# A change to a kernel

A Trainium2 kernel in raw Bass. Each change is traced through the code before it is run; then its result is given, and at the end why.

## The inputs

From the reference program:

~~~python
D_MODEL = 1024
BATCH = 1
SEQ = 1024
DEPTH = 2
GRID_W = 64
CTX_LEN = 256
HEAD_DIM = 64
ROPE_THETA = 10000.0
EPS = 1e-6
Q_BLOCK = 128
NEG_INF = -1e30
ATTN_SCALE = HEAD_DIM ** -0.5
A_HEADS = 8
A_KV_HEADS = 2
B_HEADS = 8
B_KV_HEADS = 2
B_WINDOW = 128
C_WIDTH = 512
C_CONV = 31
D_HEADS = 8
NA_KH = 8
NA_KW = 16
A_Q = A_HEADS * HEAD_DIM
A_KV = A_KV_HEADS * HEAD_DIM
B_Q = B_HEADS * HEAD_DIM
B_KV = B_KV_HEADS * HEAD_DIM
D_W = D_HEADS * HEAD_DIM
EVEN_WIDTHS = (A_Q, A_KV, A_KV, A_Q, B_Q, B_KV, B_KV, B_Q)
ODD_WIDTHS = (C_WIDTH, C_WIDTH, C_WIDTH, D_W, D_W, D_W, D_W)
EVEN_IN = sum(EVEN_WIDTHS)
ODD_IN = sum(ODD_WIDTHS)
EVEN_MIX = A_Q + B_Q
ODD_MIX = C_WIDTH + D_W
DEPTH_2 = 1
CHUNK = 64
N_MIXERS = 4
GLA_HEADS = 4
GLA_DK = (D_MODEL // 2) // GLA_HEADS
GLA_DV = D_MODEL // GLA_HEADS
GLA_GATE_RANK = 16
GLA_TAU = 16.0
GLA_IN = 2 * GLA_HEADS * GLA_DK + 2 * GLA_HEADS * GLA_DV + GLA_GATE_RANK
POOL_WINDOWS = (2, 4, 8, 16)
POOL_GROUPS = len(POOL_WINDOWS)
def setup_inputs(seed=0):
    out = dict(first_inputs(seed))
    for name, value in second_inputs(seed + 1).items():
        if name != "x":
            out[name + "_2"] = value
    return out
def setup_inputs(seed=0):
    import zlib
    import numpy as np
    out = dict(_drawn_inputs(seed))
    spreads = {}
    factors = {'mod_b': 3.976,
     'norm_g': 5.072,
     'a_q_gain': 8.0,
     'a_k_gain': 8.0,
     'b_sink': 8.0,
     'c_dw_b': 8.0,
     'c_ln_g': 7.54,
     'c_ln_b': 8.0,
     'd_rpb': 8.0,
     'ffn_norm_w_2': 4.266,
     'final_norm_w_2': 2.838,
     'gla_norm_w_2': 4.95,
     'ffn_conv_b_2': 4.321}
    for name, (base, spread) in spreads.items():
        noise = np.random.default_rng([zlib.crc32(name.encode()), seed]).standard_normal(out[name].shape)
        drawn = base * np.exp(spread * noise) if base else spread * noise
        out[name] = __import__('jax').numpy.asarray(drawn.astype(out[name].dtype))
    for name, factor in factors.items():
        out[name] = (out[name] * factor).astype(out[name].dtype)
    return out
~~~

## The kernel

This version passes the check below. Parts that the changes do not touch are left out, as marked.

~~~python
from contextlib import ExitStack
import concourse.bass as bass
from concourse import mybir
from concourse.alu_op_type import AluOpType as ALU
ACT = mybir.ActivationFunctionType
F32 = mybir.dt.float32
AX_X = mybir.AxisListType.X
P = 128
LAT, CTX, D = 1024, 256, 1024
TOK = LAT + CTX
KT = D // P
BANK = 512
SLOT = 3 * BANK
HEADS, DH, QT = 8, 64, LAT // P
EPS = 1e-6
WSLOTS = 4
UP_T, DOWN_K = 44, 22
GH, GDV, CHUNK, NCH = 4, 256, 64, LAT // 64
CONV = 31
PAD = CONV // 2
GRID = 64
D_LOCAL = 10 * GRID
D_BASE = [min(max(2 * j - 4, 0), 6) for j in range(QT)]
D_CLASS = [0, 1, 2, 2, 2, 2, 3, 4]
# ... lines 25 to 27 left out
GBASE, NW = {}, 0
for _n, _c in STREAM:
    GBASE[_n] = NW
# ... lines 31 to 75 left out
TILES = product_tiles()
TINDEX = {key: t for t, key in enumerate(TILES)}
def attention_plan(units, heads_per_group):
    n = len(units)
    groups = n // heads_per_group
    steps, tg = [], 0
    for s in range(n + 6):
        st = {"S": s if s < n else None, "T": [], "PV": s - 3 if 0 <= s - 3 < n else None,
              "NORM": None, "OT": None, "X": s - 1 if 0 <= s - 1 < n else None}
        u = s - 2
        if 0 <= u < n:
            nt = units[u]["nt"]
# ... lines 88 to 90 left out
        v = s - 4
        if 0 <= v < n and v % heads_per_group == heads_per_group - 1:
            st["NORM"] = v // heads_per_group
            st["OT"] = (tg, v // heads_per_group)
            tg += 1
# ... lines 96 to 101 stand in the diff
            return ctx.enter_context(nc.sbuf_tensor(name, shape, F32))
        def sem(name):
            return ctx.enter_context(nc.semaphore(name))
        XL = sb("x_lat", [P, KT, LAT])
        XC = sb("x_ctx", [P, KT * CTX])
        XCv = XC[:, :].rearrange("p (k n) -> p k n", k=KT)
        CST = sb("consts", [P, 3 * P])
        IDENT, ONES, BONES = CST[:, 0:P], CST[:, P:2 * P], CST[:, 2 * P:3 * P]
        V = sb("vectors", [P, NV])
        SC = sb("silu_c", [P, KT, 2])
# ... lines 112 to 122 stand in the diff
        def area(off, *shape):
            n = 1
            for x in shape:
                n *= x
            assert off + n <= ARENA, (off, n)
            v = A[:, off:off + n]
            if len(shape) == 2:
                v = v.rearrange("p (a b) -> p a b", a=shape[0])
            return v
        def vcol(name, i=0, n=1):
            return V[:, VOFF[name] + i:VOFF[name] + i + n]
        W = area(0, WSLOTS, KT * P).rearrange("p s (k m) -> p s k m", k=KT)
        H = area(4096, KT, TOK)
        QK = area(14336, 5, TOK)
        VE = area(20736, TOK // P, P)
        G = area(22016, KT, TOK)
        ROPE = area(32256, 2, LAT)
        SCR = 34304
# ... lines 141 to 148 left out
        DG = area(36984, 4, LAT)
# ... lines 150 to 175 left out
        w_in = [sem(f"weights_in_slot{i}") for i in range(WSLOTS)]
        w_mod = sem("mod_weights_used")
        ps_ready = sem("product_ready")
        ps_free = [sem(f"product_slot{i}_free") for i in range(2)]
        dve_done = sem("dve_step")
        act_done = sem("act_step")
        pool_done = sem("pool_step")
# ... lines 183 to 187 left out
        bmask_in = sem("band_mask_in")
        dmask_in = [sem(f"grid_mask_in{i}") for i in range(2)]
        bias_in = [[sem(f"bias_rows_in{i}_heads{2 * q}_{2 * q + 1}") for q in range(4)] for i in range(2)]
        bias_ready = sem("bias_ready")
        down_in = [sem(f"down_weights_in{i}") for i in range(2)]
        silu_c = sem("silu_c_ready")
# ... lines 194 to 200 stand in the diff
        sq_ready = sem("squares_ready")
        sq_used = sem("squares_summed")
        ms_ready = sem("mean_square_ready")
        sd_ready = sem("root_ready")
        hn = sem("normed_ready")
        h_ready = sem("h_ready")
        qk_done = sem("qk_ready")
# ... lines 208 to 238 left out
        def tile(ph, kind, i=0):
# ... lines 240 to 254 left out
            b += n
        ms_order = [("n0", 1), ("evA", 5), ("n1", 1), ("ln", 1), ("n2", 1), ("n3", 1), ("glaN", 4), ("n4", 1), ("n5", 1)]
        MS_BASE, b = {}, 0
        for name, n in ms_order:
# ... lines 259 to 297 stand in the diff
            b0 = D_BASE[qt] * GRID
            half = slice(64 * (h % 2), 64 * (h % 2) + 64)
            u = {"h": h, "q": QP[:, h % QP_N, :]}
            u["pad"] = (QP[half, h % QP_N, :], DQ[half, h // 2, qt * P:(qt + 1) * P])
            u["chunks"] = [(0, DK[:, h // 2, b0:b0 + 512], 512), (512, DK[:, h // 2, b0 + 512:b0 + 640], 128),
                           (640, DK[:, h // 2, LAT:TOK], CTX)]
            u["span"] = (0, D_LOCAL + CTX)
            u["v"] = [DV[:, i, h * 64:(h + 1) * 64] for i in list(range(b0 // P, b0 // P + 5)) + [QT, QT + 1]]
            u["nt"] = 7
# ... lines 307 to 334 stand in the diff
        def mod_rows(m, n=1):
            q, r = divmod(m, 4)
            b = (TB if q == 3 else tile("mod0", "mod")[1] + q * BANK) + r * P
            return ps[0:2, b:b + n * P]
        def tbank(at, tg):
            return at["tb"][tg % len(at["tb"])]
# ... lines 341 to 370 left out
        def _(sp):
            for dst, src in ((V[:, :], vec), (CST[:, :], consts)):
                sp.dma_start(dst, src).then_inc(first_loads, 16)
            def load_weight(g):
                if g >= WSLOTS:
                    s, v = weights_done(g - WSLOTS)
                    sp.wait_ge(s, v)
                sp.dma_start(A[:, (g % WSLOTS) * 1024:(g % WSLOTS + 1) * 1024], wall[g]).then_inc(w_in[g % WSLOTS], 16)
            for k in range(0, KT, 2):
                sp.dma_start(XL[:, k:k + 2, :], xl_in[:, k:k + 2, :]).then_inc(x_in[k // 2], 16)
                sp.dma_start(XCv[:, k:k + 2, :], xc_in[:, k:k + 2, :]).then_inc(x_in[k // 2], 16)
# ... lines 382 to 390 stand in the diff
                    sp.wait_ge(gm_ready, 8)
                    sp.wait_ge(ps_ready, TINDEX[("glaO", "res", 0)] + 1)
                if m == 1:
                    sp.wait_ge(ps_ready, TINDEX[("up", "up", UP_T - 1)] + 1)
                if m >= 2:
                    sp.wait_ge(ps_ready, TINDEX[("down", "res", m - 2)] + 1)
                sp.dma_start(WD[m % 2], wdown[m].rearrange("p (k m) -> p k m", k=DOWN_K)).then_inc(down_in[m % 2], 16)
            for k in range(KT):
                sp.wait_ge(h_ready, H_READY_OUT + k + 1)
                sp.dma_start(out[:, k, :], XL[:, k, :]).then_inc(outs, 16)
            sp.wait_ge(outs, 16 * KT)
        @block.gpsimd
        def _(pool):
# ... lines 404 to 418 stand in the diff
                s = cls % 2
                qt = D_CLASS.index(cls)
                if cls >= 2:
                    last = max(i for i in range(QT) if D_CLASS[i] == cls - 2)
                    pool.wait_ge(att["D"]["maxed"], (last + 1) * HEADS)
                masks = XC[:, s * D_LOCAL:(s + 1) * D_LOCAL]
                pool.dma_start(masks, dmask[cls]).then_inc(dmask_in[s], 16)
                if cls == 0:
                    pool.wait_ge(table_in, 16)
                    pool.wait_ge(ps_ready, TINDEX[("od", "dg", 3)] + 1)
# ... lines 429 to 437 left out
                for q in range(4):
# ... lines 439 to 441 left out
                    for h in (2 * q, 2 * q + 1):
                        dst = BT[:, s, h * D_LOCAL:(h + 1) * D_LOCAL]
                        pool.tensor_tensor(dst, dst, masks, ALU.add).then_inc(bias_ready, 1)
            pool.wait_ge(mix_ready, 4)
            pool.memset(QP[64:128, 0::2, :], 0.0).then_inc(pads_zeroed, 1)
            pool.memset(QP[0:64, 1::2, :], 0.0).then_inc(pads_zeroed, 1)
            pool.wait_ge(pads_zeroed, 2)
            for cls in range(5):
# ... lines 450 to 456 stand in the diff
            pool.dma_start(GSMALL_2, wgate2).then_inc(small_in, 16)
        @block.tensor
        def _(pe):
            def wait_slot(t):
                if t >= 2:
                    pe.wait_ge(ps_free[t % 2], t // 2)
            def wait_weight(g):
                pe.wait_ge(w_in[g % WSLOTS], 16 * (g // WSLOTS + 1))
# ... lines 465 to 545 left out
            def attention(name, t_next):
                at = att[name]
                units = at["units"]
                for s in range(2):
                    pe.wait_ge(ps_free[s], (t_next + 1 - s) // 2)
                for st in at["plan"]:
                    def scores(i):
# ... lines 553 to 566 left out
                    def transposes(i):
                        tg, u, j, n, _ = st["T"][i]
                        if i == 0:
                            pe.wait_ge(at["exped"], u + 1)
                        tb = wait_bank(tg)
# ... lines 572 to 575 left out
                    def values(j0, j1):
                        v = st["PV"]
                        u = units[v]
                        if j0 == 0:
                            for x in tgs(at, v):
                                pe.wait_ge(*tfree(at, x[0]))
                            if v % HEADS == 0 and v:
                                pe.wait_ge(at["normed"], v // HEADS)
# ... lines 584 to 586 left out
                        if j1 == u["nt"]:
                            mm.then_inc(at["pv"], 1)
                    ns = len(units[st["S"]]["chunks"]) if st["S"] is not None else 0
                    nt = units[st["PV"]]["nt"] if st["PV"] is not None else 0
# ... lines 591 to 599 left out
                    if st["OT"]:
                        tg, g = st["OT"]
                        pe.wait_ge(at["normed"], g + 1)
                        tb = wait_bank(tg)
                        for x in range(4):
                            mm = pe.transpose(ps[:, tb + x * P:tb + (x + 1) * P], at["ON"][:, x * P:(x + 1) * P], IDENT)
# ... lines 606 to 624 stand in the diff
            norm_sums("n1")
            g0 = GBASE["od"]
            for j in range(4):
                for x, kind in enumerate(("cgl", "cv")):
                    first = j == 0 and x == 0
                    product(("od", kind, j), g0 + 2 * j + x, hrow, lat, (lambda k: (h_ready, 8 + k + 1)) if first else None)
# ... lines 631 to 719 left out
            steps = GH * NCH
            def kv(i):
# ... lines 722 to 773 left out
        def _(act):
            count = [0]
            def link(ins):
                count[0] += 1
                ins.then_inc(act_done, 1)
                act.wait_ge(act_done, count[0])
# ... lines 780 to 836 left out
            def attention(name):
                at = att[name]
                units = at["units"]
                def pad_queries(u):
                    if u >= QP_N:
                        act.wait_ge(at["scores"], u - QP_N + 1)
                    act.activation(*units[u]["pad"], ACT.Copy).then_inc(q_padded, 1)
                if name == "D":
                    act.wait_ge(pads_zeroed, 2)
                    for u in range(3):
                        pad_queries(u)
                for n_st, st in enumerate(at["plan"]):
                    if name == "D" and n_st + 3 < len(units):
                        pad_queries(n_st + 3)
                    if st["X"] is not None:
                        u = st["X"]
                        c0, c1 = units[u]["span"]
                        o = (u % 2) * SLOT
                        act.wait_ge(at["maxed"], u + 1)
                        masked = units[u]["mask"] is not None
                        if u >= 2 and not masked:
                            act.wait_ge(at["t_ready"], tgs(at, u - 2)[-1][0] + 1)
                        src = at["P"][:, u % 2, 0:c1 - c0] if masked else ps[:, o + c0:o + c1]
                        g, h = divmod(u, HEADS)
                        act.activation(at["P"][:, u % 2, 0:c1 - c0], src, ACT.Exp, bias=ST[:, g % 2, 1, h:h + 1],
                                       accum_out=ST[:, g % 2, 2, h:h + 1]).then_inc(at["exped"], 1)
                        if at["sink"] and h == HEADS - 1:
                            act.wait_ge(at["sink_in"], g + 1)
                            act.activation(ST[:, g % 2, 3, :], ST[:, g % 2, 3, :], ACT.Exp).then_inc(at["sink_out"], 1)
                    for tg, u, j, n, eng in st["T"]:
                        if eng == "act":
# ... lines 868 to 877 stand in the diff
            modulate(1, 8)
            for j in range(4):
                t, o = ready("od", "cgl", j)
                if j:
# ... lines 882 to 884 left out
                act.nop().then_inc(ps_free[t % 2], 1)
            def evac(key, dst, n, func=ACT.Copy, scale=1.0):
                t, o = ready(*key)
                act.activation(dst, ps[:, o:o + n], func, scale=scale).then_inc(ps_free[t % 2], 1)
                act.wait_ge(ps_free[t % 2], t // 2 + 1)
                act.nop().then_inc(g_ready, 1)
# ... lines 891 to 977 left out
        def _(dve):
            count = [0]
            def link(ins):
                count[0] += 1
                ins.then_inc(dve_done, 1)
                dve.wait_ge(dve_done, count[0])
# ... lines 984 to 1037 left out
            def rope(m):
                if n_rope[0]:
                    dve.wait_ge(qk_done, n_rope[0])
# ... lines 1041 to 1045 left out
                dve.tensor_tensor(x, x, SW, ALU.add).then_inc(qk_done, 1)
            def even_half(ph, first):
# ... lines 1048 to 1056 left out
                for m in range(5):
                    if first:
                        if m >= 1:
                            qknorm(m - 1)
                    else:
                        dve.wait_ge(raw_ready, m + 1)
                        rope(m)
# ... lines 1064 to 1070 stand in the diff
                for m in range(0 if first else 4):
                    dve.wait_ge(w_mod, MOD0 + 2 * m + 2)
                    dve.tensor_tensor(MOD[:, 0, MOD0 + 2 * m:MOD0 + 2 * m + 2, :],
                                      ps[:, TB:TB + 4].rearrange("p (m a) -> p m a", a=2),
                                      vcol("mod_b", MOD0 + 2 * m, 2).unsqueeze(2).to_broadcast([P, 2, 2]), ALU.add)\
# ... lines 1076 to 1078 left out
            def attention(name):
                at = att[name]
                units = at["units"]
                for st in at["plan"]:
                    if st["NORM"] is not None:
                        g = st["NORM"]
                        s = g % 2
                        dve.wait_ge(at["pv"], (g + 1) * HEADS)
                        dve.wait_ge(at["exped"], (g + 1) * HEADS)
                        if at["sink"]:
                            dve.wait_ge(at["sink_out"], g + 1)
                            link(dve.tensor_tensor(ST[:, s, 2, :], ST[:, s, 2, :], ST[:, s, 3, :], ALU.add))
                        link(dve.reciprocal(ST[:, s, 2, :], ST[:, s, 2, :]))
                        dve.tensor_tensor(at["ON"].rearrange("p (h d) -> p h d", d=DH),
                                          ps[:, OB:OB + 512].rearrange("p (h d) -> p h d", d=DH),
                                          ST[:, s, 2, :].unsqueeze(2).to_broadcast([P, HEADS, DH]), ALU.mult)\
                           .then_inc(at["normed"], 1)
# ... lines 1096 to 1100 left out
                    if st["OT"]:
# ... lines 1102 to 1104 left out
                        gv = at["gate"](a, b)
                        tb = tbank(at, tg)
# ... lines 1107 to 1110 left out
                    if st["S"] is not None:
# ... lines 1112 to 1114 left out
                        c0, c1 = un["span"]
                        o = (u % 2) * SLOT
                        dve.wait_ge(at["scores"], u + 1)
                        mx, nm = ST[:, g % 2, 0, h:h + 1], ST[:, g % 2, 1, h:h + 1]
                        if un["mask"] is None:
                            if at["sink"]:
                                link(dve.tensor_reduce(mx, ps[:, o + c0:o + c1], AX_X, ALU.max))
                            else:
                                dve.tensor_reduce(nm, ps[:, o + c0:o + c1], AX_X, ALU.max, negate=True).then_inc(at["maxed"], 1)
                        else:
                            pt = at["P"][:, u % 2, 0:c1 - c0]
                            if u >= 2:
                                dve.wait_ge(at["t_ready"], tgs(at, u - 2)[-1][0] + 1)
                            if un["mask"] == "grid":
                                cls = D_CLASS[g]
                                dve.wait_ge(bias_ready, cls * HEADS + h + 1)
# ... lines 1131 to 1135 left out
                                dve.tensor_scalar(nm, nm, -1.0, None, ALU.mult).then_inc(at["maxed"], 1)
                            else:
                                link(dve.tensor_tensor_reduce(pt, ps[:, o + c0:o + c1], un["mask"], 1.0, -3e38,
                                                              ALU.add, ALU.max, mx))
                        if at["sink"]:
                            dve.scalar_tensor_tensor(nm, mx, -1.0, NSINK[:, h:h + 1], ALU.mult, ALU.min).then_inc(at["maxed"], 1)
                            if h == HEADS - 1:
                                dve.wait_ge(at["maxed"], u + 1)
# ... lines 1144 to 1157 stand in the diff
                        if gated == 0:
                            dve.scalar_tensor_tensor(XCv[:, m, :], ps[:, o + LAT:o + TOK], MOD[:, 0, 16 + m, 1:2], XCv[:, m, :],
                                                     ALU.mult, ALU.add)
                        dve.scalar_tensor_tensor(XL[:, m, :], ps[:, o:o + LAT], MOD[:, gated, 16 + m, 0:1], XL[:, m, :],
                                                 ALU.mult, ALU.add).then_inc(ps_free[t % 2], 1)
                    dve.wait_ge(ps_free[t % 2], t // 2 + 1)
                    dve.engine_nop().then_inc(x_done, 1)
# ... lines 1165 to 1177 left out
            for j in range(4):
                t, o = ready("od", "cv", j)
                dve.wait_ge(sig_ready, j + 1)
                dve.tensor_tensor(U[:, j, PAD:PAD + LAT], ps[:, o:o + LAT], SG, ALU.mult).then_inc(ps_free[t % 2], 1)
                dve.wait_ge(ps_free[t % 2], t // 2 + 1)
                dve.engine_nop().then_inc(u_done, 1)
# ... lines 1184 to 1193 left out
            for j in range(4):
                dve.scalar_tensor_tensor(U[:, j, PAD:PAD + LAT], ps[:, o:o + LAT], -1.0 / 512, U[:, j, PAD:PAD + LAT],
                                         ALU.mult, ALU.add).then_inc(ln_sub, 1)
            dve.wait_ge(ln_sub, 4)
            dve.engine_nop().then_inc(ps_free[t % 2], 1)
            t, o = ready("od", "lnv")
            mean_square("ln", 0, o, t, XC[:, LAT:2 * LAT], LAT, 512)
            for j in range(4):
                dve.tensor_tensor(U[:, j, PAD:PAD + LAT], U[:, j, PAD:PAD + LAT], XC[:, LAT:2 * LAT], ALU.mult).then_inc(ln_mul, 1)
            for j in range(4):
                dve.wait_ge(ln_act, j + 1)
                dve.wait_ge(g_ready, G_BASE["cg"] + j + 1)
                dve.tensor_tensor(CG[:, j, :], CG[:, j, :], U[:, j, PAD:PAD + LAT], ALU.mult).then_inc(mix_ready, 1)
            dve.wait_ge(mix_ready, 4)
            dve.wait_ge(g_ready, G_BASE["od_end"])
            link(dve.memset(ZERO, 0.0))
            attention("D")
            residual("odO", 1, "n2")
            norm("n2", "final_g", lambda k: XL[:, k, :])
# ... lines 1213 to 1219 stand in the diff
                    dve.wait_ge(kd_ready, m)
                link(dve.tensor_scalar(S01[:, 0, :], ps[:, o:o + LAT], vcol("gate_b", m), None, ALU.add))
                dve.engine_nop().then_inc(ps_free[t % 2], 1)
                dve.engine_nop().then_inc(zb_ready, 1)
                dve.wait_ge(sp_ready, m + 1)
                link(dve.scalar_tensor_tensor(S01[:, 1, :], S01[:, 0, :], 0.0, S01[:, 1, :], ALU.min, ALU.subtract))
                link(dve.tensor_tensor_scan(S01[:, 0, :], SMASK, S01[:, 1, :], 0.0, ALU.mult, ALU.add))
                gs = S01[:, 0, :].rearrange("p (c s) -> p c s", s=CHUNK)
                dve.tensor_tensor(S01[:, 1, :].rearrange("p (c s) -> p c s", s=CHUNK),
                                  gs[:, :, CHUNK - 1:CHUNK].to_broadcast([P, NCH, CHUNK]), gs, ALU.subtract).then_inc(gc_ready, 1)
                dve.wait_ge(ge_ready, m + 1)
                dve.wait_ge(g_ready, G_BASE["od_end"] + m + 1)
                dve.tensor_tensor(GKT[:, m, :], GKT[:, m, :], S01[:, 1, :], ALU.mult).then_inc(kd_ready, 1)
            for i in range(GH * NCH):
# ... lines 1234 to 1239 left out
                kv = ps[:, (i % 4) * BANK:(i % 4) * BANK + GDV]
                if c == 0:
                    dve.tensor_copy(STATE[:, i % 2, :], kv).then_inc(st_ready, 1)
                else:
                    dve.scalar_tensor_tensor(STATE[:, i % 2, :], STATE[:, (i - 1) % 2, :], DEC[:, h, c:c + 1], kv,
                                             ALU.mult, ALU.add).then_inc(st_ready, 1)
# ... lines 1246 to 1271 left out
def kernel(**inputs):
# ... lines 1273 to 1283 left out
    at = 0
    for name, width in (("aq", 512), ("ak", 128), ("av", 128), ("ag", 512), ("bq", 512), ("bk", 128), ("bv", 128), ("bg", 512)):
# ... lines 1286 to 1325 left out
    bmask = np.concatenate([band, zero, band[:, :256], zero], axis=1).astype(f)
# ... lines 1327 to 1330 left out
    for cls in range(5):
        qt = D_CLASS.index(cls)
        for half in range(2):
# ... lines 1334 to 1351 left out
~~~

## The check

Each version is built for the chip and then run in the instruction-level simulator with its race detector on. The run must end, and the outputs must be finite and agree with the reference within bounds. A version can fail by a data race, a semaphore race, a deadlock, NaN or inf, wrong values, a read of memory that it has not written, or a refusal by the build. The simulator fills memory that was never written with NaN and refuses most reads of bytes that still belong to an earlier tile. The race detector takes semaphore waits and drains, with what follows from them, as order. Queue order serves between TensorE's matmuls and transposes, except in the row-tile case below; on another engine it does not order a compute instruction's write after an earlier compute instruction's read, whatever the distance. It also counts as data races, when nothing orders them, two engines on one PSUM bank and 32-partition quadrant, reads included; two matmuls from different row tiles of one tiling mode into one bank and quadrant; and two Pool instructions in which different Q7 cores both read or both write the same 16 partitions, the cores being counted from each operand's start partition. A wait on an engine's compute instruction covers its earlier compute instructions. Most reads of SBUF or PSUM bytes last written under another tensor's name are refused, padding included.

## Change 1, to the kernel above

~~~diff
--- before.py
+++ after.py
@@ -96,6 +96,26 @@
         steps.append(st)
     assert groups * heads_per_group == n
     return steps
+def group_plan(sizes):
+    items = [(g, j) for g, n in enumerate(sizes) for j in range(n)]
+    first = [sum(sizes[:g]) for g in range(len(sizes) + 1)]
+    steps = [dict() for _ in range(len(items) + 24)]
+    at = -1
+    for n, (g, j) in enumerate(items):
+        steps[n]["F"] = n
+        at = max(at + 1, first[g + 1] - 1 + 2)
+        steps[at]["B"] = n
+        steps[at + 2]["PV"] = n
+        if j == 0:
+            steps[first[g + 1]]["MT"] = g
+            steps[at]["NB"] = g
+        if j == sizes[g] - 1:
+            steps[at + 3]["OE"] = g
+            steps[at + 3]["DEN"] = g
+            steps[at + 4]["MIX"] = g
+    while not steps[-1]:
+        steps.pop()
+    return items, first, steps
 def program(nc, wall, wdown, wglr, wgate2, vec, xl_in, xc_in, consts, ropes, bmask, dmask, rpb, out):
     with ExitStack() as ctx:
         def sb(name, shape):
@@ -112,11 +132,11 @@
         MOD = sb("modulation", [P, 2, 24, 2])
         MA = sb("mod_scale", [P, 2, KT, 2])
         GQ = sb("q_gain_scaled", [P, 1])
-        ST = sb("softmax_stats", [P, 2, 4, 8])
+        ST = sb("softmax_stats", [P, 4, 4, 8])
         DEC = sb("chunk_decay", [P, GH, NCH])
         NSINK = sb("negated_sink", [P, HEADS])
         MODRAW = sb("modulation_raw", [P, 24, 2])
-        ARENA = 41760
+        ARENA = 41728
         A = sb("arena", [P, ARENA])
         expanded = nc.dram_tensor("expanded_bias", (HEADS, RPB_ROWS, GRID, GRID), F32, kind="Internal").ap()
         ps = ctx.enter_context(nc.psum_tensor("ps", [P, 8 * BANK], F32))
@@ -194,7 +214,7 @@
         mod_ready = sem("modulation_ready")
         late_mod_read = sem("late_modulation_sums_read")
         rows_in_sbuf = sem("modulation_rows_in_sbuf")
-        keys_ready = sem("keys_of_each_half_ready")
+        x_back = [sem("residual_low_tiles_back"), sem("residual_high_tiles_and_context_back")]
         q_padded = sem("queries_padded")
         pads_zeroed = sem("query_pads_zeroed")
         x_done = sem("residual_written")
@@ -259,39 +279,19 @@
             MS_BASE[name] = b
             b += n
         scale_q = DH ** -0.5
-        KZ = [QK[:, 4, :], area(39936, TOK)]
-        def unit_a(qt, h, ctx_q):
-            kz = KZ[h // 4]
-            qcol = (LAT if ctx_q else 0) + qt * P
-            u = {"h": h, "q": QK[:, h % 4, qcol:qcol + P]}
-            vs = slice(64 * (h // 4), 64 * (h // 4) + 64)
+        MASK_PREV, MASK_NEXT = area(SCR + 6656, P), area(SCR + 6656 + P, P)
+        RING_A = [XL[:, k, :] for k in range(KT)] + [area(SCR + 1024 * i, 1024) for i in range(6)]
+        RING_B = [XL[:, k, :] for k in range(4, KT)] + [area(SCR + 1024 * i, 1024) for i in range(5)]
+        KEY_MAX, PROB_SUM = XC[:, 0:1024], XC[:, 1024:2048]
+        O_EVAC = area(SCR + 6144, BANK)
+        def group_a(qt, ctx_q):
+            c0 = (LAT if ctx_q else 0) + qt * P
+            return {"q": (c0, c0 + P), "keys": [(i, None) for i in ((QT, QT + 1) if ctx_q else range(QT + 2))]}
+        def group_b(qt, ctx_q):
             if ctx_q:
-                u["chunks"] = [(0, kz[:, LAT:TOK], CTX)]
-                u["v"] = [VE[:, QT + i, vs] for i in range(2)]
-                u["span"] = (0, CTX)
-            else:
-                u["chunks"] = [(c, kz[:, c:c + n], n) for c, n in ((0, 512), (512, 512), (LAT, CTX))]
-                u["v"] = [VE[:, i, vs] for i in range(TOK // P)]
-                u["span"] = (0, TOK)
-            u["mask"] = None
-            u["nt"] = len(u["v"])
-            u["gate"] = (qcol, qcol + P)
-            return u
-        BM = area(SCR + 4 * 640 + BANK, 1152)
-        def unit_b(qt, h, ctx_q):
-            u = unit_a(qt, h, ctx_q)
-            if not ctx_q:
-                kz = KZ[h // 4]
-                vs = slice(64 * (h // 4), 64 * (h // 4) + 64)
-                lo, hi = max(qt - 1, 0), min(qt + 2, QT)
-                w = (hi - lo) * P
-                u["chunks"] = [(BANK - w, kz[:, lo * P:hi * P], w),
-                               (BANK, kz[:, LAT:TOK], CTX)]
-                u["span"] = (BANK - w, BANK + CTX)
-                u["v"] = [VE[:, i, vs] for i in list(range(lo, hi)) + [QT, QT + 1]]
-                u["nt"] = len(u["v"])
-                u["mask"] = BM[:, 640:1152] if qt == QT - 1 else BM[:, (128 if qt == 0 else 0):640]
-            return u
+                return group_a(qt, True)
+            near = [(qt - 1, MASK_PREV)] * (qt > 0) + [(qt, None)] + [(qt + 1, MASK_NEXT)] * (qt < QT - 1)
+            return {"q": (qt * P, (qt + 1) * P), "keys": near + [(QT, None), (QT + 1, None)]}
         QP_N = 4
         QP = XC[:, 2 * D_LOCAL:2 * D_LOCAL + QP_N * P].rearrange("p (s q) -> p s q", s=QP_N)
         def unit_d(qt, h):
@@ -307,28 +307,48 @@
             u["mask"] = "grid"
             u["gate"] = (qt * P, (qt + 1) * P)
             return u
-        att_units = {
-            "A": [unit_a(q, h, False) for q in range(QT) for h in range(HEADS)]
-            + [unit_a(q, h, True) for q in range(2) for h in range(HEADS)],
-            "B": [unit_b(q, h, False) for q in range(QT) for h in range(HEADS)]
-            + [unit_b(q, h, True) for q in range(2) for h in range(HEADS)],
-            "D": [unit_d(q, h) for q in range(QT) for h in range(HEADS)],
-        }
+        S_T, NM_BC, PV_O, MISC = 0, 4 * BANK, 6 * BANK, 7 * BANK
+        lat_ctx = [(q, False) for q in range(QT)] + [(q, True) for q in range(2)]
+        soft = {}
+        for name, groups, ring, g_rows in (("A", [group_a(*x) for x in lat_ctx], RING_A, 0),
+                                           ("B", [group_b(*x) for x in lat_ctx], RING_B, 4)):
+            items, first, plan = group_plan([len(gr["keys"]) for gr in groups])
+            at = {"groups": groups, "items": items, "first": first, "plan": plan, "ring": ring, "g_rows": g_rows,
+                  "sink": name == "B"}
+            for x in ("st", "filled", "masked", "maxed", "max_t", "reduced", "neg_max", "bcast", "shifted", "exped", "pooled",
+                      "pv", "o_out", "den", "recip", "r_bcast", "scaled", "mixed", "sink_in", "sink_out"):
+                at[x] = sem(f"att{name}_{x}")
+            at["is_masked"] = [groups[g]["keys"][j][1] is not None for g, j in items]
+            at["max_before"] = [first[g] - g for g in range(len(groups) + 1)]
+            at["misc"] = []
+            for st in plan:
+                at["misc"] += [("MT", st["MT"], 0), ("MT", st["MT"], 1)] if "MT" in st else []
+                at["misc"] += [("DEN", st["DEN"], 0)] if "DEN" in st else []
+                at["misc"] += [("MIX", st["MIX"], 0)] if "MIX" in st else []
+            soft[name] = at
+        def in_ring(at, n):
+            k = sum(at["is_masked"][:n + 1])
+            return (at["masked"], k) if at["is_masked"][n] else (at["filled"], n + 1 - k)
+        def pooled_upto(at, n):
+            g, j = at["items"][n]
+            return at["max_before"][g] + max(j, 1)
+        def misc_free(at, use):
+            i = at["misc"].index(use)
+            if i == 0:
+                return None
+            kind, g, h = at["misc"][i - 1]
+            return (at["reduced"], 2 * g + h + 1) if kind == "MT" else (at["recip" if kind == "DEN" else "scaled"], g + 1)
+        att_units = {"D": [unit_d(q, h) for q in range(QT) for h in range(HEADS)]}
         att = {}
         for name, units in att_units.items():
-            width = {"A": TOK, "B": 640, "D": D_LOCAL + CTX}[name]
-            base = SCR if name != "D" else 14336
+            width = D_LOCAL + CTX
+            base = 14336
             at = {"units": units, "plan": attention_plan(units, HEADS),
                   "P": area(base, 2, width), "PT": area(base + 2 * width, 2, width),
-                  "ON": area(base + 4 * width, BANK),
-                  "gate": (lambda a, b: G[:, 0:4, a:b]) if name == "A" else
-                          (lambda a, b: G[:, 4:8, a:b]) if name == "B" else
-                          (lambda a, b: DG[:, :, a:b]),
-                  "sink": name == "B"}
-            at["tb"] = [6 * BANK] if name == "A" else [6 * BANK, 2 * BANK]
+                  "ON": area(base + 4 * width, BANK), "gate": lambda a, b: DG[:, :, a:b], "sink": False, "tb": [6 * BANK, 2 * BANK]}
             at["t_free"] = [sem(f"att{name}_t_free{i}") for i in range(len(at["tb"]))]
-            for s in ("scores", "maxed", "exped", "t_ready", "pv", "normed", "sink_in", "sink_out", "mixed"):
-                at[s] = sem(f"att{name}_{s}")
+            for x in ("scores", "maxed", "exped", "t_ready", "pv", "normed", "sink_in", "sink_out", "mixed"):
+                at[x] = sem(f"att{name}_{x}")
             att[name] = at
         TB, OB = 6 * BANK, 7 * BANK
         MROW = area(14336, MOD0 * P)[0:2, :]
@@ -382,9 +402,17 @@
             for g in range(NW):
                 if g == MOD0:
                     sp.dma_start(ROPE, ropes).then_inc(rope_in, 16)
+                if g == GBASE["evB"] + WSLOTS:
+                    sp.wait_ge(soft["A"]["mixed"], 10)
+                    sp.dma_start(XL[:, 0:4, :], xl_in[:, 0:4, :]).then_inc(x_back[0], 16)
                 if g == GBASE["evO"]:
                     sp.wait_ge(qk_done, 10)
-                    sp.dma_start(BM, bmask).then_inc(bmask_in, 16)
+                    sp.dma_start(MASK_PREV, bmask[:, 256:384]).then_inc(bmask_in, 16)
+                    sp.dma_start(MASK_NEXT, bmask[:, 0:128]).then_inc(bmask_in, 16)
+                if g == GBASE["evO"] + WSLOTS:
+                    sp.wait_ge(soft["B"]["mixed"], 10)
+                    sp.dma_start(XCv, xc_in).then_inc(x_back[1], 16)
+                    sp.dma_start(XL[:, 4:8, :], xl_in[:, 4:8, :]).then_inc(x_back[1], 16)
                 load_weight(g)
             for m in range(KT):
                 if m == 0:
@@ -404,15 +432,23 @@
             pool.wait_ge(w_mod, MOD0)
             src = bass.AP(rpb.tensor, RPB_AT(0, 0), [[31, HEADS * RPB_ROWS], [-1, GRID], [1, GRID]])
             pool.dma_start(expanded.rearrange("h r q k -> (h r) q k"), src).then_inc(table_in, 16)
-            pool.memset(KZ[1][0:64, :], 0.0).then_inc(pool_done, 1)
-            for n in range(2):
-                pool.wait_ge(qk_done, 5 * (n + 1))
-                pool.tensor_copy(KZ[1][64:128, :], KZ[0][64:128, :]).then_inc(pool_done, 1)
-                pool.wait_ge(pool_done, 2 * n + 2)
-                pool.memset(KZ[0][64:128, :], 0.0).then_inc(pool_done, 1)
-                pool.wait_ge(pool_done, 2 * n + 3)
-                pool.nop().then_inc(keys_ready, 1)
-            pool.wait_ge(att["B"]["mixed"], 10)
+            def prob_sums(at):
+                for n, (g, j) in enumerate(at["items"]):
+                    if j == 0:
+                        continue
+                    pool.wait_ge(at["exped"], n + 1)
+                    ring = at["ring"]
+                    if j == 1:
+                        if g:
+                            pool.wait_ge(at["den"], g)
+                        one = ring[(n - 1) % len(ring)]
+                    else:
+                        pool.wait_ge(at["pooled"], pooled_upto(at, n) - 1)
+                        one = PROB_SUM
+                    pool.tensor_tensor(PROB_SUM, one, ring[n % len(ring)], ALU.add).then_inc(at["pooled"], 1)
+            prob_sums(soft["A"])
+            prob_sums(soft["B"])
+            pool.wait_ge(soft["B"]["mixed"], 10)
             pool.memset(U[:, :, 0:PAD], 0.0).then_inc(u_zero, 1)
             pool.memset(U[:, :, PAD + LAT:LAT + 2 * PAD], 0.0).then_inc(u_zero, 1)
             def bias(cls):
@@ -450,7 +486,7 @@
                 bias(cls)
             pool.wait_ge(ps_ready, TINDEX[("odO", "res", KT - 1)] + 1)
             pool.memset(SMASK, 1.0).then_inc(pool_done, 1)
-            pool.wait_ge(pool_done, 6)
+            pool.wait_ge(pool_done, 1)
             pool.memset(SMASK.rearrange("p (c s) -> p c s", s=CHUNK)[:, :, 0:1], 0.0).then_inc(pool_done, 1)
             pool.wait_ge(bias_ready, 5 * HEADS)
             pool.dma_start(GSMALL_W, wglr).then_inc(small_in, 16)
@@ -606,19 +642,93 @@
                         mm.then_inc(at["t_ready"], 1)
                     if nt:
                         values(nt // 2, nt)
+            def soft_attention(at, t_next):
+                ring, groups, items, first = at["ring"], at["groups"], at["items"], at["first"]
+                for sl in range(2):
+                    pe.wait_ge(ps_free[sl], (t_next + 1 - sl) // 2)
+                def misc_wait(*use):
+                    w = misc_free(at, use)
+                    if w:
+                        pe.wait_ge(*w)
+                def max_transposes(g, half):
+                    pe.wait_ge(at["maxed"], at["max_before"][g + 1])
+                    misc_wait("MT", g, half)
+                    for x in range(4):
+                        mm = pe.transpose(ps[:, MISC + x * P:MISC + (x + 1) * P],
+                                          KEY_MAX[:, (4 * half + x) * P:(4 * half + x + 1) * P], IDENT)
+                    mm.then_inc(at["max_t"], 1)
+                for st in at["plan"]:
+                    if "NB" in st:
+                        g = st["NB"]
+                        pe.wait_ge(at["neg_max"], g + 1)
+                        if g:
+                            pe.wait_ge(at["shifted"], first[g])
+                        for h in range(HEADS):
+                            mm = pe.transpose(ps[:, NM_BC + h * P:NM_BC + (h + 1) * P],
+                                              ST[:, g % 4, 1, h:h + 1].to_broadcast([P, P]), IDENT)
+                        mm.then_inc(at["bcast"], 1)
+                    if "F" in st:
+                        n = st["F"]
+                        g, j = items[n]
+                        kt = groups[g]["keys"][j][0]
+                        c0, c1 = groups[g]["q"]
+                        if n >= 2:
+                            pe.wait_ge(*in_ring(at, n - 2))
+                        for half in range(2):
+                            r = slice(64 * half, 64 * half + 64)
+                            o = S_T + (2 * (n % 2) + half) * BANK
+                            mm = pe.matmul(ps[:, o:o + BANK], QK[r, 4, kt * P:(kt + 1) * P], QK[r, 0:4, c0:c1],
+                                           start=True, stop=True)
+                        mm.then_inc(at["st"], 1)
+                    if "MT" in st:
+                        max_transposes(st["MT"], 0)
+                    if "PV" in st:
+                        n = st["PV"]
+                        g, j = items[n]
+                        kt = groups[g]["keys"][j][0]
+                        pe.wait_ge(at["exped"], n + 1)
+                        if j == 0 and g:
+                            pe.wait_ge(at["o_out"], g)
+                        p = ring[n % len(ring)]
+                        for kv in range(2):
+                            for half in range(2):
+                                r = slice(64 * half, 64 * half + 64)
+                                o = PV_O + 256 * kv
+                                heads = p[:, kv * BANK:(kv + 1) * BANK].rearrange("p (x a q) -> p x a q", x=2, a=2)[:, :, half, :]
+                                mm = pe.matmul(ps[r, o:o + 256], VE[:, kt, 64 * kv:64 * kv + 64], heads,
+                                               start=(j == 0 and kv == 0), stop=(j == len(groups[g]["keys"]) - 1),
+                                               skip_group_check=True)
+                        mm.then_inc(at["pv"], 1)
+                    if "MT" in st:
+                        max_transposes(st["MT"], 1)
+                    if "DEN" in st:
+                        g = st["DEN"]
+                        pe.wait_ge(at["pooled"], at["max_before"][g + 1])
+                        misc_wait("DEN", g, 0)
+                        for h in range(HEADS):
+                            mm = pe.matmul(ps[:, MISC + 2 * h:MISC + 2 * h + 2], PROB_SUM[:, h * P:(h + 1) * P], ONES[:, 0:2],
+                                           start=True, stop=True)
+                        mm.then_inc(at["den"], 1)
+                    if "MIX" in st:
+                        g = st["MIX"]
+                        pe.wait_ge(at["recip"], g + 1)
+                        misc_wait("MIX", g, 0)
+                        for x in range(4):
+                            for half in range(2):
+                                h = 2 * x + half
+                                mm = pe.matmul(ps[64 * half:64 * half + 64, MISC + x * P:MISC + (x + 1) * P],
+                                               ST[:, g % 4, 2, h:h + 1].to_broadcast([P, 64]), IDENT, start=True, stop=True)
+                        mm.then_inc(at["r_bcast"], 1)
             even_half("evA", True)
             pe.wait_ge(qk_done, 5)
-            pe.wait_ge(keys_ready, 1)
             pe.wait_ge(v_ready, 10)
-            attention("A", TINDEX[("evB", "qk", 0)])
-            pe.wait_ge(att["A"]["exped"], len(att["A"]["units"]))
-            pe.wait_ge(att["A"]["mixed"], 10)
+            soft_attention(soft["A"], TINDEX[("evB", "qk", 0)])
+            pe.wait_ge(soft["A"]["mixed"], 10)
             even_half("evB", False)
             pe.wait_ge(qk_done, 10)
-            pe.wait_ge(keys_ready, 2)
             pe.wait_ge(v_ready, 20)
-            attention("B", TINDEX[("evO", "res", 0)])
-            pe.wait_ge(att["B"]["mixed"], 10)
+            soft_attention(soft["B"], TINDEX[("evO", "res", 0)])
+            pe.wait_ge(soft["B"]["mixed"], 10)
             for m in range(KT):
                 product(("evO", "res", m), GBASE["evO"] + 4 * m, lambda k, c, n: G[:, k, c:c + n], full)
                 late_modulation([GBASE["evO"] + 4 * m + 1 + i for i in range(3)])
@@ -868,10 +978,36 @@
                             act.wait_ge(at["t_ready"], tg + 1)
                             act.activation(at["PT"][:, u % 2, j * P:(j + n) * P], ps[:, tbank(at, tg):tbank(at, tg) + n * P], ACT.Copy)\
                                .then_inc(tfree(at, tg)[0], 1)
+            def soft_attention(at):
+                ring, items = at["ring"], at["items"]
+                for st in at["plan"]:
+                    if "OE" in st:
+                        g = st["OE"]
+                        act.wait_ge(at["pv"], at["first"][g + 1])
+                        if g:
+                            act.wait_ge(at["mixed"], g)
+                        act.activation(O_EVAC, ps[:, PV_O:PV_O + BANK], ACT.Copy).then_inc(at["o_out"], 1)
+                    if "F" in st and not at["is_masked"][st["F"]]:
+                        n = st["F"]
+                        act.wait_ge(at["st"], n + 1)
+                        if n >= len(ring):
+                            act.wait_ge(at["pv"], n - len(ring) + 1)
+                            act.wait_ge(at["pooled"], pooled_upto(at, n - len(ring)))
+                        o = S_T + 2 * (n % 2) * BANK
+                        act.activation(ring[n % len(ring)], ps[:, o:o + 2 * BANK], ACT.Copy).then_inc(at["filled"], 1)
+                    if at["sink"] and "NB" in st:
+                        g = st["NB"]
+                        act.wait_ge(at["sink_in"], g + 1)
+                        act.activation(ST[:, g % 4, 3, :], ST[:, g % 4, 3, :], ACT.Exp).then_inc(at["sink_out"], 1)
+                    if "B" in st:
+                        n = st["B"]
+                        act.wait_ge(at["shifted"], n + 1)
+                        p = ring[n % len(ring)]
+                        act.activation(p, p, ACT.Exp).then_inc(at["exped"], 1)
             even_half("evA", True)
-            attention("A")
+            soft_attention(soft["A"])
             even_half("evB", False)
-            attention("B")
+            soft_attention(soft["B"])
             squares("n1")
             root("n1", 0, NRS("n1"))
             act.wait_ge(mod_ready, 2)
@@ -1064,7 +1200,7 @@
                 for i in range(TOK // P):
                     t, o = ready(ph, "v", i)
                     if not first and i == 0:
-                        dve.wait_ge(att["A"]["pv"], 80)
+                        dve.wait_ge(soft["A"]["pv"], len(soft["A"]["items"]))
                     dve.tensor_copy(VE[:, i, :], ps[:, o:o + P]).then_inc(ps_free[t % 2], 1)
                     dve.wait_ge(ps_free[t % 2], t // 2 + 1)
                     dve.engine_nop().then_inc(v_ready, 1)
@@ -1144,14 +1280,86 @@
                                 dve.tensor_tensor(ST[:, g % 2, 3, :], ST[:, g % 2, 1, :], vcol("sink", 0, 8), ALU.add)\
                                    .then_inc(at["sink_in"], 1)
             link(dve.tensor_scalar(NSINK[:, :], vcol("sink", 0, 8), -1.0, None, ALU.mult))
+            def soft_attention(at):
+                ring, groups, items, first = at["ring"], at["groups"], at["items"], at["first"]
+                for st in at["plan"]:
+                    if "F" in st:
+                        n = st["F"]
+                        g, j = items[n]
+                        p = ring[n % len(ring)]
+                        if at["is_masked"][n]:
+                            dve.wait_ge(at["st"], n + 1)
+                            if n >= len(ring):
+                                dve.wait_ge(at["pv"], n - len(ring) + 1)
+                                dve.wait_ge(at["pooled"], pooled_upto(at, n - len(ring)))
+                            o = S_T + 2 * (n % 2) * BANK
+                            dve.tensor_tensor(p.rearrange("p (h q) -> p h q", h=HEADS),
+                                              ps[:, o:o + 2 * BANK].rearrange("p (h q) -> p h q", h=HEADS),
+                                              groups[g]["keys"][j][1].unsqueeze(1).to_broadcast([P, HEADS, P]), ALU.add)\
+                               .then_inc(at["masked"], 1)
+                        if j:
+                            dve.wait_ge(*in_ring(at, n))
+                            if j == 1:
+                                dve.wait_ge(*in_ring(at, n - 1))
+                                if g:
+                                    dve.wait_ge(at["max_t"], 2 * g)
+                                one = ring[(n - 1) % len(ring)]
+                            else:
+                                dve.wait_ge(at["maxed"], at["max_before"][g] + j - 1)
+                                one = KEY_MAX
+                            dve.tensor_tensor(KEY_MAX, one, p, ALU.max).then_inc(at["maxed"], 1)
+                    if "B" in st:
+                        n = st["B"]
+                        g, j = items[n]
+                        if j == 0:
+                            dve.wait_ge(at["bcast"], g + 1)
+                        p = ring[n % len(ring)]
+                        dve.tensor_tensor(p, ps[:, NM_BC:NM_BC + 1024], p, ALU.add).then_inc(at["shifted"], 1)
+                    if "MT" in st:
+                        g = st["MT"]
+                        nm = ST[:, g % 4, 1, :]
+                        for half in range(2):
+                            dve.wait_ge(at["max_t"], 2 * g + half + 1)
+                            dve.tensor_reduce(nm[:, 4 * half:4 * half + 4],
+                                              ps[:, MISC:MISC + BANK].rearrange("p (h k) -> p h k", h=4), AX_X, ALU.max,
+                                              negate=True).then_inc(at["reduced"], 1)
+                        dve.wait_ge(at["reduced"], 2 * g + 2)
+                        if at["sink"]:
+                            link(dve.tensor_tensor(nm, nm, NSINK[:, :], ALU.min))
+                            dve.tensor_tensor(ST[:, g % 4, 3, :], nm, vcol("sink", 0, 8), ALU.add).then_inc(at["sink_in"], 1)
+                        dve.engine_nop().then_inc(at["neg_max"], 1)
+                    if "DEN" in st:
+                        g = st["DEN"]
+                        r = ST[:, g % 4, 2, :]
+                        dve.wait_ge(at["den"], g + 1)
+                        den = ps[:, MISC:MISC + 2 * HEADS].rearrange("p (h a) -> p h a", a=2)[:, :, 0]
+                        if at["sink"]:
+                            dve.wait_ge(at["sink_out"], g + 1)
+                            link(dve.tensor_tensor(r, den, ST[:, g % 4, 3, :], ALU.add))
+                            dve.reciprocal(r, r).then_inc(at["recip"], 1)
+                        else:
+                            dve.reciprocal(r, den).then_inc(at["recip"], 1)
+                    if "MIX" in st:
+                        g = st["MIX"]
+                        c0, c1 = groups[g]["q"]
+                        gv = G[:, at["g_rows"]:at["g_rows"] + 4, c0:c1]
+                        dve.wait_ge(at["r_bcast"], g + 1)
+                        dve.tensor_tensor(gv, ps[:, MISC:MISC + BANK].rearrange("p (m q) -> p m q", m=4), gv, ALU.mult)\
+                           .then_inc(at["scaled"], 1)
+                        dve.wait_ge(at["scaled"], g + 1)
+                        dve.wait_ge(at["o_out"], g + 1)
+                        dve.tensor_tensor(gv, O_EVAC.rearrange("p (m q) -> p m q", m=4), gv, ALU.mult).then_inc(at["mixed"], 1)
             even_half("evA", True)
-            attention("A")
+            soft_attention(soft["A"])
             even_half("evB", False)
-            dve.wait_ge(bmask_in, 16)
-            attention("B")
+            dve.wait_ge(bmask_in, 32)
+            soft_attention(soft["B"])
             def residual(ph, gated, next_norm):
                 for m in range(KT):
                     t, o = ready(ph, "res", m)
+                    if gated == 0 and m in (0, 4):
+                        dve.wait_ge(x_back[0], 16)
+                        dve.wait_ge(x_back[1], 32)
                     if gated is None:
                         dve.tensor_tensor(XL[:, m, :], ps[:, o:o + LAT], XL[:, m, :], ALU.add).then_inc(ps_free[t % 2], 1)
                     else:
@@ -1213,7 +1421,7 @@
             for k in range(KT):
                 add_squares("n3", k)
             norm("n3", "mix_g", lambda k: HG[:, k, :])
-            dve.wait_ge(pool_done, 7)
+            dve.wait_ge(pool_done, 2)
             for m in range(4):
                 t, o = ready("gla", "z", m)
                 if m:
~~~

### Trace

1. Hunks in order.
   - `group_plan` is new: step keys F, B, PV, MT, NB, OE, DEN, MIX.
   - `ST` goes from 2 to 4 slots; `ARENA` goes from 41760 to 41728.
   - `keys_ready` goes, `x_back` arrives.
   - `KZ`, `BM` and the A/B units become rings in `XL` and the arena, `KEY_MAX`/`PROB_SUM` in `XC`, `O_EVAC`, and two masks. PSUM: `S_T` banks 0-3, `NM_BC` 4-5, `PV_O` 6, `MISC` 7.
   - SP reloads `XL`/`XC` and loads the masks. Pool drops the key copies and adds `prob_sums`; `pool_done` targets move.
   - PE, ACT and DVE each gain `soft_attention`. The VE guard and the residual waits change.

2. Space. `ST` adds 64 floats per partition and the arena gives back 32, so growth is 128 bytes. `NV` is left out, so no total can be formed. Arena ends: the A ring reaches 34304+6144=40448, `O_EVAC` 40960, masks 41216, `DG` 41080, all below 41728. Other left-out areas cannot be judged.

3. Head layout. Scores use rows `r` of `QK[r,4]` and `QK[r,0:4]`, giving head 4*half+x at column 128*(4*half+x). That equals the old `KZ[h // 4]` with `QK[:, h % 4]`. PV picks 4kv+2x+half into rows of that half at 256kv+128x, hence tile m=2kv+x holds head 2m+half. MIX writes head 2x+half to the same place. `NM_BC` is ordered by h and matches the scores.

4. Are the masks transposed correctly? Keys are now on partitions. For the previous tile a pair is allowed when key >= query, which is row >= column. The third band block has that form, and `MASK_PREV` takes `bmask[:, 256:384]`. `MASK_NEXT` takes the first block, row <= column. With a symmetric window both agree. Their wait is `bmask_in` 32, the full count of two DMAs.

5. Accumulation bits. PV starts only at j=0, kv=0, once per half. Half 0 clears quadrants 0-1 and half 1 clears 2-3 of bank 6. The kv=1 columns then find clear bits and overwrite, and later j adds, as the Trainium skill's PSUM page describes. The start flags in MISC mark single-shot products, so nothing is lost. Score row tiles 0 and 64 write banks 0/1 or 2/3, never a shared one.

6. A schedule by hand. Sizes are 10 x8, 2, 2, so there are 84 items. Group 0: B at steps 11-20, PV at 13-22, MT 10, DEN 23, MIX 24. Item 14 reuses slot 0 at step 14 and waits `pv` 1 (step 13) and `pooled` 1 (item 1 exped at step 12). Item 24 needs item 10: `pooled_upto` = 9+1 = 10, whose Pool instruction waits `den` 1 at PE step 23, before step 24. Last items: B at 93-94, MIX at 98, within 108 steps.

7. B schedule. Sizes 4, 5x6, 4, 2, 2 give 42 items; from item 4 on B is at n+6 and PV at n+8, and slot reuse is at n+9. Item 13 needs item 4: PV at 12, and pooled item 5 needs exped at 11 and `den` 1 at 11. Item 18 needs item 9: `den` 2 at PE step 17. The final group has B 46-47, DEN 50, MIX 51. No cycle appears.

8. Could one step lock? PE does NB, F, MT0, PV, MT1, DEN, MIX; DVE does F, B, MT, DEN, MIX. NB waits `neg_max` from an earlier MT step and `shifted` from earlier B steps. MT1 waits `reduced` of MT0; the PV between them needs ACT work: exped from two steps back and `o_out`. OE waits only `pv` and `mixed` from earlier steps. `misc` lists MT, MT, DEN, MIX in PE's order. This closes.

9. Does the in-place shift race with the earlier DVE maximum read of the same slot? Queue order would not serve. The shift follows `bcast` g+1; PE raised it after `neg_max` g+1, which DVE signalled after all maxima of the group. That is order. ACT's exp waits `shifted`; PE and Pool wait `exped`. Slot refills wait both `pv` and `pooled`, for the masked DVE writer too.

10. Other reuse. `KEY_MAX` at j=1 waits `max_t` 2g; later j waits `maxed`. `PROB_SUM` at j=1 waits `den` g, else `pooled`. `O_EVAC` waits `mixed` g. `NM_BC` is rewritten after `shifted` first[g]; score banks after `in_ring(n-2)`; bank 6 after `o_out`; bank 7 by `misc_free`. No PSUM bank has two engines at once. ST slot g%4: the old readers are behind `bcast`, `sink_out` and `r_bcast`, all awaited by DVE steps earlier.

11. Phase edges. Entering A, both product slots are awaited, while banks 6 and 7 are first written after DVE or ACT signals that cover their earlier reads. `G` is read without `g_ready`; ACT wrote the gates before its first `filled`, which DVE waits on. PE waits `mixed` 10 before the next half, and evB's VE write waits 84 PV steps. B's first `PROB_SUM` write is ordered through `exped`.

12. Residual restoration. XL 0:4 returns after A's `mixed` 10; B's ring uses only XL 4:8. XL 4:8 and XC return after B's `mixed` 10. DVE waits 16 and 32 before its first residual. The reloads precede weights evB+4 and evO+4, which the attention awaited there does not need. `xl_in` is still the right value, since the shown code updates the residual no earlier than evO.

13. Masks and `O_EVAC` against hidden scratch: the region 40448-41216 belonged to `KZ[1]` in the passing code through both halves, so even-half scratch cannot live there. Mask DMAs also wait `qk_done` 10, after Pool's former use vanished.

14. Pool counts. The five removed increments turn target 6 into 1 and 7 into 2: consistent. DEN contracts 128 keys against `ONES`, giving per-query sums; the sink term exp(nm+sink) is added with nm capped by `NSINK`. Each DVE instruction has one PSUM input; Pool touches SBUF only.

15. The riskiest new access is the in-place shift and exp in the ring beside the readers on PE, Pool and DVE; `bcast`, `shifted`, `exped`, `pv` and `pooled` order each pair. The residue is the smaller arena against left-out areas. The forecast is a pass.

Verdict before the run: it passes the check (chance of passing: 86 in 100).

### Result

The version passed the check. It also gave the right result on a Trainium2 chip.

## Why change 1 passed

A near version failed with a data race:

~~~text
RaceCondition: Single-core race (core 0)
READ(softmax_stats) without proper synchronization with prior op WRITE(softmax_stats) which is Activation instruction #326, but this READ is only synchronized with Activation instructions through #325.
Prior Instruction I-9368 : ACT Activation wait:S[attB_sink_in]>=10 out=[dt.float32@softmax_stats_set+56:[[64, 128], [1, 8]]] in=[dt.float32@softmax_stats_set+56:[[64, 128], [1, 8]], 0, 1, 0] func=ActivationFunctionType.Exp  update:S[attB_sink_out]++1
[cut]
~~~

From that version to this one (the hunks that bear on the fault; 4 others are left out):

~~~diff
--- before.py
+++ after.py
@@ -133,9 +133,9 @@
         MA = sb("mod_scale", [P, 2, KT, 2])
         GQ = sb("q_gain_scaled", [P, 1])
-        ST = sb("softmax_stats", [P, 2, 4, 8])
+        ST = sb("softmax_stats", [P, 4, 4, 8])
         DEC = sb("chunk_decay", [P, GH, NCH])
         NSINK = sb("negated_sink", [P, HEADS])
         MODRAW = sb("modulation_raw", [P, 24, 2])
-        ARENA = 41760
+        ARENA = 41728
         A = sb("arena", [P, ARENA])
         expanded = nc.dram_tensor("expanded_bias", (HEADS, RPB_ROWS, GRID, GRID), F32, kind="Internal").ap()
@@ -995,5 +999,5 @@
                         g = st["NB"]
                         act.wait_ge(at["sink_in"], g + 1)
-                        act.activation(ST[:, g % 2, 3, :], ST[:, g % 2, 3, :], ACT.Exp).then_inc(at["sink_out"], 1)
+                        act.activation(ST[:, g % 4, 3, :], ST[:, g % 4, 3, :], ACT.Exp).then_inc(at["sink_out"], 1)
                     if "B" in st:
                         n = st["B"]
@@ -1323,14 +1327,14 @@
                         if at["sink"]:
                             link(dve.tensor_tensor(nm, nm, NSINK[:, :], ALU.min))
-                            dve.tensor_tensor(ST[:, g % 2, 3, :], nm, vcol("sink", 0, 8), ALU.add).then_inc(at["sink_in"], 1)
+                            dve.tensor_tensor(ST[:, g % 4, 3, :], nm, vcol("sink", 0, 8), ALU.add).then_inc(at["sink_in"], 1)
                         dve.engine_nop().then_inc(at["neg_max"], 1)
                     if "DEN" in st:
                         g = st["DEN"]
-                        r = ST[:, g % 2, 2, :]
+                        r = ST[:, g % 4, 2, :]
                         dve.wait_ge(at["den"], g + 1)
                         den = ps[:, MISC:MISC + 2 * HEADS].rearrange("p (h a) -> p h a", a=2)[:, :, 0]
                         if at["sink"]:
                             dve.wait_ge(at["sink_out"], g + 1)
-                            link(dve.tensor_tensor(r, den, ST[:, g % 2, 3, :], ALU.add))
+                            link(dve.tensor_tensor(r, den, ST[:, g % 4, 3, :], ALU.add))
                             dve.reciprocal(r, r).then_inc(at["recip"], 1)
                         else:
~~~

The tightest place is the tail of attention B. Its group sizes are 4, five six times, 4, 2, 2, and the short context groups let new maxima run ahead of old denominators. By `group_plan`, group 7 has `DEN` at step 46, while group 9 has `MT` at step 42 and `NB` at step 46.

With two slots, both groups use slot 1. The message names the ACT Exp waiting `attB_sink_in` >= 10, which is group 9, at element 56 = 32 + 24, the sink row of slot 1. The unsynchronized read is likely group 7's DVE addition in `DEN`: it waits for `den` 8 and `sink_out` 8, and nothing makes it wait for group 9's Exp. DVE's own step-42 write would also have replaced group 7's term before step 46 (not run separately).

With `ST[:, g % 4, 3, :]`, group 7 uses slot 3 and group 9 slot 1. The previous user of slot 1 is group 5, whose `DEN` is at step 37, before 42. Its addition is a `link`, so DVE waits for that read to complete before it writes group 9's term, and ACT is behind `sink_in`. Group 8 likewise follows group 4, whose `DEN` is at step 32.

The deciding rule is the checker's: a semaphore wait orders only what it covers. The slot distances come from the code.

The trace in hindsight. Step 10 decides the real risk, since it places the old readers of slot `g%4` behind earlier DVE waits. It gives no steps, though: the missing counts are `MT` 9 at 42 against `DEN` 7 at 46 and `DEN` 5 at 37. Step 15 ranked the ring's in-place shift as riskiest, while the near run broke in `ST`. The recounts in steps 6 and 7 hold: 84 and 42 items, B's last `DEN` at 50 and `MIX` at 51. The build and the run settle step 2's open space total. Steps 2, 4, 11, 12 and 13 leaned partly on left-out lines, such as the band's form and the gate writes.

To carry over. When a software pipeline keeps per-group statistics in `g % N` slots, compute the step of the next writer and of the last reader for the shortest groups at the tail, where the reuse distance is smallest.
